# A change to a kernel

A Trainium2 kernel in raw Bass. Each change is traced through the code before it is run; then its result is given, and at the end why.

## The inputs

From the reference program:

~~~python
D_MODEL = 1024
BATCH = 1
SEQ = 512
DEPTH = 2
GRID_W = 64
CTX_LEN = 256
HEAD_DIM = 64
GROUP_W = D_MODEL // 4
N_HEADS = GROUP_W // HEAD_DIM
N_KV_HEADS = N_HEADS // 2
GQ = N_HEADS // N_KV_HEADS
KV_W = N_KV_HEADS * HEAD_DIM
IN_W = 5 * GROUP_W + 2 * (GROUP_W + 2 * KV_W)
SHORT_CONV = 3
CONF_CONV = 31
WINDOW = 128
Q_BLOCK = 128
N_EXPERTS = 16
EXPERT_FF = D_MODEL
CAPACITY_FACTOR = 2
ROPE_THETA = 10000.0
EPS = 1e-6
DEPTH_2 = 1
GDN_HEADS = 4
GDN_HEAD_DIM = 128
GDN_WIDTH = GDN_HEADS * GDN_HEAD_DIM
CONV_WIDTH = 4
CHUNK = 64
SWA_HEADS = 8
SWA_HEAD_DIM = 64
SWA_WIDTH = SWA_HEADS * SWA_HEAD_DIM
DILATED_CONFIGS = ((128, 1), (512, 4), (2048, 16))
BAND_BLOCK = 128
MIX_WIDTH = GDN_WIDTH + SWA_WIDTH
IN_SIZES = (3 * GDN_WIDTH, GDN_WIDTH, GDN_HEADS, GDN_HEADS, SWA_WIDTH, SWA_WIDTH, SWA_WIDTH)
IN_COLS = sum(IN_SIZES)
IN_SPLITS = tuple(int(c) for c in np.cumsum(IN_SIZES)[:-1])
D_FF = 2816
FFN_CONV_WIDTH = 3
RMS_EPS = 1e-6
L2_EPS = 1e-6
def setup_inputs(seed=0):
    out = dict(first_inputs(seed))
    for name, value in second_inputs(seed + 1).items():
        if name != "x":
            out[name + "_2"] = value
    return out
def setup_inputs(seed=0):
    import zlib
    import numpy as np
    out = dict(_drawn_inputs(seed))
    spreads = {}
    factors = {'ada_b': 2.932,
     'norm1_g': 6.313,
     'norm2_g': 6.537,
     'conv_b_b': 64.0,
     'conv_ln_g': 200.0,
     'conv_ln_b': 200.0,
     'sink': 8.0,
     'q_norm_g': 57.565,
     'k_norm_g': 179.969,
     'final_g': 4.461,
     'ln1_2': 3.564,
     'gdn_norm_2': 6.349,
     'ln2_2': 11.122,
     'ln_f_2': 21.485}
    for name, (base, spread) in spreads.items():
        noise = np.random.default_rng([zlib.crc32(name.encode()), seed]).standard_normal(out[name].shape)
        drawn = base * np.exp(spread * noise) if base else spread * noise
        out[name] = __import__('jax').numpy.asarray(drawn.astype(out[name].dtype))
    for name, factor in factors.items():
        out[name] = (out[name] * factor).astype(out[name].dtype)
    return out
~~~

## The kernel

This version passes the check below. Parts that the changes do not touch are left out, as marked.

~~~python
import numpy as np
import concourse.bass as bass
from concourse import mybir
from contextlib import ExitStack
F32 = mybir.dt.float32
F32R = mybir.dt.float32r
U32 = mybir.dt.uint32
ALU = mybir.AluOpType
ACT = mybir.ActivationFunctionType
AX = mybir.AxisListType
D = 1024
# ... lines 12 to 18 stand in the diff
V_C, V_CC = 0, 8
V_L = 16
V_ADA, V_N1, V_N2, V_CA, V_CB, V_CBB, V_LG, V_LB, V_LN = 0, 48, 56, 64, 70, 132, 134, 136, 138
V_LN1, V_LN2, V_CQ, V_FC = V_L + 2 * V_LN, V_L + 2 * V_LN + 8, V_L + 2 * V_LN + 16, V_L + 2 * V_LN + 64
NVEC = V_FC + 66
R_GDN, R_SINK, R_QK = 0, 128, 136
NROW = R_QK + 768
C_ID, C_ONE, C_MP, C_MN, C_IOTA, C_ROPE, C_LEV, C_CAU = 0, 128, 256, 384, 512, 576, 1088, 1984
C_TOK = 2112
BG_W = 36
NCONST = C_TOK + 6
# ... lines 30 to 50 left out
class Ring:
    def __init__(self, slots, freed):
        self.slots, self.freed, self.i = slots, freed, -1
    def take(self, *free):
        self.i += 1
        k, before = self.slots[self.i % len(self.slots)], {}
# ... lines 57 to 60 left out
        return k, [(done.sem, n) for done, n in before.items()]
def shaped(mem, off, dims):
    n = int(np.prod(dims))
    assert off + n <= mem.shape[1], (off, n)
    v = mem[:, off:off + n]
    if len(dims) == 1:
        return v
# ... lines 68 to 77 stand in the diff
        for k0, nj, c0, cw in halves:
            ld = dict(name=name, lead=lead, row=row + 128 * k0, col=col + c0, nj=nj, cw=cw, at=laid.get(name, 0),
# ... lines 80 to 93 stand in the diff
        for u in units:
            add("ada_w", (l,), 0, 8, u * 512, 512, "raw")
    ada(0, range(4))
    for l in range(2):
        first, start = len(loads), len(steps)
        for c0, cw in ((768, 512), (0, 512), (512, 256)):
            add("w_in", (l,), 0, 8, c0, cw, "f")
        for c0 in (1280, 1792):
# ... lines 102 to 107 left out
        for half in (0, 512):
            add("w_out", (l,), 0, 8, half, 512, "k")
        for e in range(17):
# ... lines 111 to 117 left out
            if e == 0:
                wide = len(loads) - (4 if l else 5)
# ... lines 120 to 122 left out
        for ld in loads[wide:]:
            ld["slots"] = (7, 8, 9, 4, 5, 6, 10, 0, 1, 2, 3) if l else (4, 5, 6, 8, 3, 12, 13, 9, 11, 1, 2, 0)
        for ld in loads[wide - (4 if l else 3):]:
            ld["expert"] = True
        if l == 0:
            last = len(loads)
# ... lines 129 to 131 left out
    for c0 in (0, 512, 1024):
        add("w_in2", (), 0, 8, c0, 512, "f")
    add("w_bg2", (), 0, 8, 0, BG_W, "f")
    for c0 in (2056, 2568):
        add("w_in2", (), 0, 8, c0, 512, "f")
    add("w_in2", (), 0, 8, 3080, 512, "k")
    add("w_in2", (), 0, 8, 1536, 512, "k")
    third, mix = len(loads), len(steps)
# ... lines 140 to 161 stand in the diff
        layer = ld["lead"][0] if "expert" in ld else layer
        if k >= NRING and (k, layer) not in fresh and not k in (4, 5, 6, 10):
            fresh.add((k, layer))
            ld["fresh"] = layer
        last[k] = ld
        for st in ld["steps"]:
# ... lines 168 to 177 stand in the diff
    ahead, done = [], 0
    for used in range(len(steps)):
        now = []
# ... lines 181 to 187 stand in the diff
                break
# ... lines 189 to 195 stand in the diff
    return (max(0, t - 1), min(4, t + 2)) if m == 0 else (0, 4)
def groups(m, t, h):
    b0, b1 = span(m, t)
    return (2 * (b1 - b0 + 2) + 3) // 4
def attention_plan(l, need_ctx):
    T = 6
    items = [(m, t, h) for m in range(2) for t in range(T if need_ctx else 4) for h in (0, 2, 1, 3)]
    parts = [0, 1] if need_ctx else [0]
    units = [(0, u) for u in range(4, 12)] + [(1, u) for u in EARLY] if need_ctx else []
    plan, keys, now = [], [], [0]
# ... lines 206 to 253 left out
    pairs = len(items) // 2
# ... lines 255 to 309 left out
    for _ in later:
# ... lines 311 to 313 left out
    parts = (0, 1) if need_ctx else (0,)
# ... lines 315 to 317 left out
def experts_plan(need_ctx):
    T = 6 if need_ctx else 4
    plan, late, work = [], [], []
    picked, routed, sent, done, given, spreads = set(), set(), [], {}, set(), set()
# ... lines 322 to 372 left out
        for half in range(2):
# ... lines 374 to 387 left out
        for _ in range((2, 0)[q] if need_ctx else (0, 2)[q]):
# ... lines 389 to 433 left out
    plan = []
# ... lines 435 to 488 left out
def program(nc, vecs, rows, frow, heads, consts, hconst, bias, x, ctxt, ada_w, w_in, w_out, router,
            w_gate, w_up, w_down, w_in2, w_bg2, w_out2, w_gate2, w_up2, w_down2, out):
    with ExitStack() as es:
# ... lines 492 to 495 left out
        VEC = sb("VEC", 128, NVEC)
        ROW = sb("ROW", 128, NROW)
        CON = sb("CON", 128, NCONST)
        RT_W = sb("ROUTER", 128, 2, 8, 32)
        X = sb("X", 128, 6, D)
        RING = sb("RING", 128, NRING, 2048)
        with nc.sbuf_tensor("WHL", [128, 2, NQ, 1024], F32R) as WHL:
            WH, WL = WHL[:, 0, :, :], WHL[:, 1, :, :]
        WIDE = sb("WIDE", 128, 3, 2048)
# ... lines 505 to 514 left out
        with nc.sbuf_tensor("AS", [128, 15360], F32R) as AS:
            pass
        AR = sb("AR", 128, 15360)
        with nc.sbuf_tensor("RR", [128, 12288], F32R) as RR:
            pass
        RF = sb("RF", 128, 12288)
        VECY, TM0, TM1 = sb("VECY", 128, 1024)[:, :], sb("TM0", 128, 512)[:, :], sb("TM1", 128, 512)[:, :]
        PS = es.enter_context(nc.psum_tensor("PS", [128, 4096], F32))
# ... lines 523 to 531 left out
        weights_in = [sem(f"weights_in{i}") for i in range(NRING + 11)]
        P, A, V, G = Done(pe), Done(act), Done(dve), Done(pool)
        N_CONSTS = 16 * 3
        def ar(off, *dims):
            return shaped(AR, off, dims)
        def rf(off, *dims):
            return shaped(RF, off, dims)
        def asp(off, *dims):
# ... lines 540 to 546 stand in the diff
            n = ld["nj"] * ld["cw"]
            return weights_at[ld["name"]][ld["at"]:ld["at"] + 128 * n].rearrange("(p n) -> p n", n=n)
        def landing(ld):
            if ld["slot"] < NRING:
                b = RING[:, ld["slot"], :]
            elif ld["slot"] == NRING:
                b = X[:, 4:6, :].rearrange("p a b -> p (a b)")
            elif ld["slot"] < NRING + 4:
                b = WIDE[:, ld["slot"] - NRING - 1, :]
            else:
                b = (rf(8192, 2048), rf(10240, 2048), ar(4096, 2048), rf(6144, 2048), ar(2048, 2048),
                     *(X[:, t:t + 2, :].rearrange("p a b -> p (a b)") for t in (0, 2)))[ld["slot"] - NRING - 4]
            return b[:, 0:ld["nj"] * ld["cw"]]
        def load_buffer(ld):
# ... lines 561 to 568 stand in the diff
            return PS[:, 512 * k[0]:512 * k[-1] + 512]
        def score(l, i, wl):
# ... lines 571 to 582 left out
        AB, CH, UB, SG = ar(6144, 2, 768), ar(7680, 2, 768), ar(9216, 2, 768), ar(10752, 2, 768)
# ... lines 584 to 634 left out
        HTH2, HTL2 = rr(0, 8, 512), rr(4096, 8, 512)
# ... lines 636 to 645 left out
        WF, XS = WIDE[:, :, :].rearrange("p a b -> p (a b)"), X[:, 4:6, :].rearrange("p a b -> p (a b)")
# ... lines 647 to 656 left out
        RW, NWT = ar(8192, 4, 4, 128), ar(6144, 4, 512)
        ST, VNS, OS = AT[:, 0, :], [AT[:, 1, :], AT[:, 2, :]], [AT[:, 3, :], CMS[0]]
        YAT = rf(2048, 4, 512)
        YH2 = [asp(512 * j, 512) for j in range(4)] + [rr(8192 + 512 * j, 512) for j in range(4)]
# ... lines 661 to 675 stand in the diff
                            ).then_inc(tokens_in[t // 2], 16)
            e.dma_start(X[:, 4:6, :], ctxt.rearrange("(t p) d -> p t d", p=128)).then_inc(tokens_in[2], 16)
            for ld in loads:
                if "consts" in ld:
                    e.dma_start(CON[:, C_MP:NCONST], consts[:, C_MP:NCONST]).then_inc(consts_in, 16)
                    e.dma_start(ROW[:, :], rows.to_broadcast([128, NROW])).then_inc(consts_in, 16)
# ... lines 682 to 699 left out
                if ld["after"] is not None:
                    e.wait_ge(pe, P["w", ld["after"]])
                if ld["before"] is not None:
                    for st in ld["before"]["steps"]:
                        if st["raw"]:
                            e.wait_ge(pe, P["w", st["i"]])
                        elif st["pool"]:
# ... lines 707 to 712 stand in the diff
                        e.wait_ge(sums_out, 16 * 6)
                    elif layer == 0 and ld["slot"] in (9, 11):
# ... lines 715 to 718 left out
                    elif ld["slot"] != NRING:
                        e.wait_ge(pe, P["pv", 1, 31])
                e.dma_start(landing(ld), in_dram(ld)).then_inc(weights_in[ld["slot"]], 16)
            for t in range(4):
                e.wait_ge(dve, V["out", t])
                e.dma_start(out[128 * t:128 * t + 128, :], HN3[:, t, :]).then_inc(stored, 16)
            e.wait_ge(stored, 64)
        def tensor(e):
            todo, freed = iter(steps), {}
            every = Ring([(i,) for i in range(8)], freed)
            def bank(ring, key, *free):
                k, before = ring.take(*free)
                for s, n in before:
                    e.wait_ge(s, n)
                where[key] = k
                return held(*key)
            def weights():
                st = next(todo)
                if st["raw"]:
                    ld = loads[st["load"]]
                    e.wait_ge(weights_in[ld["slot"]], 16 * ld["n"])
                    return st, load_buffer(ld), None
                if st["pool"]:
                    e.wait_ge(pool, G["lo", st["i"]])
                else:
                    e.wait_ge(dve, V["lo", st["i"]])
                return (st, *halves(st))
# ... lines 746 to 750 left out
            def ada(ring, l, u, q):
# ... lines 752 to 759 left out
                st, w, _ = weights()
# ... lines 761 to 763 left out
            def turn_tiles(hn, key, name, free, features=range(8), tiles=range(4)):
                if tiles[0] == 0:
                    for j in features:
                        bank(every, name(j), free(j))
                for t in tiles:
                    e.wait_ge(dve, V["hn", key, t])
                    for j in features:
                        ins = e.transpose(held(*name(j))[:, 128 * t:128 * t + 128], hn[:, t, 128 * j:128 * j + 128], IDN)
                        if t == 3:
                            ins.then_inc(pe, P(name(j)))
# ... lines 774 to 780 left out
            def project(l, need_ctx):
                parts = [(0, 0, 512)] + ([(1, 512, 256)] if need_ctx else [])
# ... lines 783 to 949 left out
            def route(l, need_ctx):
                T = 6 if need_ctx else 4
# ... lines 952 to 992 left out
                def tokens(a, xs, st, w, begin, end):
                    for i in range(4):
                        j, r = st["k0"] + i, 64 * (i % 2)
                        ins = e.matmul(a[r:r + 64, :], xs[:, j, 0:64], w[:, i, :], start=begin and i < 2, stop=end and i > 1)
                    return ins
# ... lines 998 to 1097 left out
            def columns(names, fresh=None, ring=every):
                for c, name in enumerate(names):
                    st, h, lo = weights()
                    o = bank(ring, name[1], (name[0], name[1]))
                    for j in range(8):
                        if c == 0 and fresh is not None:
                            e.wait_ge(dve, V[fresh, j])
                        e.matmul(o, h[:, j, :], HTH2[:, j, :], start=j == 0, stop=False)
                        e.matmul(o, h[:, j, :], HTL2[:, j, :], start=False, stop=False)
                        ins = e.matmul(o, lo[:, j, :], HTH2[:, j, :], start=False, stop=j == 7)
                    ins.then_inc(pe, P(("w", st["i"]), name[1]))
            def tokens(ring, name, on, k, n, hi, lo_, nt=4, steps=1, only=None, held_steps=None):
                held_steps = held_steps or [weights() for _ in range(steps)]
                for t in range(nt) if only is None else (only,):
                    if n == 0:
                        bank(ring, (*name, t), (on, (*name, t)))
                    o, z = held(*name, t), slice(128 * t, 128 * t + 128)
                    for m, (st, h, lo) in enumerate(held_steps):
                        for i in range(2):
                            j = n + 2 * m + i
                            e.matmul(o, hi(j)[:, z], h[:, i, :], start=j == 0, stop=False)
                            e.matmul(o, hi(j)[:, z], lo[:, i, :], start=False, stop=False)
                            ins = e.matmul(o, lo_(j)[:, z], h[:, i, :], start=False, stop=j == k - 1)
                        names = [(*name, t)] if n + 2 * m == k - 2 else []
                        if t == nt - 1:
                            ins.then_inc(pe, P(("w", st["i"]), *names))
                        elif names:
                            ins.then_inc(pe, P(*names))
# ... lines 1126 to 1314 left out
            st, h, lo = weights()
            o = bank(every, ("bg",), (A, ("beta",)), (V, ("graw",)))
            for j in range(8):
                for n, (w, x_) in enumerate(((h, HTH2), (h, HTL2), (lo, HTH2))):
# ... lines 1319 to 1322 left out
            for half in range(2):
                for n in range(4 * (1 - half), 8 - 4 * half, 2):
# ... lines 1325 to 1344 stand in the diff
                for st in next(todo):
                    if st["raw"]:
# ... lines 1347 to 1361 stand in the diff
                elif q == 2:
# ... lines 1363 to 1365 left out
                    e.activation(ROW4, held("ada", l, u), ACT.Copy).then_inc(act, A(("adarow", l, u)))
            def preload(fn, c):
                e.activation(SM[0:1, c:c + 1], CON[0:1, C_ONE:C_ONE + 1], fn)
            def square(dst, key, t, src, c):
                e.activation(dst, src[:, t, :], ACT.Square, accum_out=SM[:, c + t:c + t + 1]).then_inc(act, A(("ss", key, t)))
            def root(key, t, c):
                e.wait_ge(dve, V["ms", key, t])
                e.activation(SM[:, c + t:c + t + 1], SM[:, c + t:c + t + 1], ACT.Sqrt).then_inc(act, A(("rms", key, t)))
            def normalise(dst, key, ready, first=0):
                for t, (sm, n) in enumerate(ready, first):
                    e.wait_ge(sm, n)
                    square(dst[:, t, :], key, t, X, 0)
                    if t > first:
                        root(key, t - 1, 6)
                root(key, first + len(ready) - 1, 6)
# ... lines 1381 to 1395 left out
            def project(l, need_ctx):
                parts = [(0, 0, 512)] + ([(1, 512, 256)] if need_ctx else [])
# ... lines 1398 to 1548 left out
            def route(l, need_ctx):
                T = 6 if need_ctx else 4
# ... lines 1551 to 1648 left out
            def tokens(k):
                for n in range(0, k, 2):
                    weights()
            def columns(names, fin):
                for name in names:
                    weights()
                    fin(name)
# ... lines 1656 to 1802 left out
            for l in range(2):
                need_ctx = l == 0
                T = 6 if need_ctx else 4
# ... lines 1806 to 1854 left out
            e.activation(AZ, AZ, ACT.Exp, scale=-1.0).then_inc(act, A(("gexp",)))
# ... lines 1856 to 1859 left out
            tokens(8)
            tokens(6)
            preload(ACT.Sqrt, 504)
            normalise(HN3, "2c", [(dve, V["mix2", 1, t]) for t in range(4)])
# ... lines 1864 to 1900 stand in the diff
                    weights()
# ... lines 1902 to 1918 left out
            def mean_square(key, t, c=0):
                e.wait_ge(act, A["ss", key, t])
                e.tensor_scalar(SM[:, 6 + t:7 + t], SM[:, t:t + 1], 1.0 / D, EPS, ALU.mult, ALU.add).then_inc(dve, V(("ms", key, t)))
            def scaled(dst, key, t, gain=None):
                rs = SM[:, 6 + t:7 + t]
                e.wait_ge(act, A["rms", key, t])
# ... lines 1925 to 1939 left out
            def normalise(dst, key, n):
                for t in range(n):
                    mean_square(key, t)
                    if t:
                        scaled(dst, key, t - 1)
                scaled(dst, key, n - 1)
# ... lines 1946 to 1951 left out
            def project(l, need_ctx):
                parts = [(0, 0, 512)] + ([(1, 512, 256)] if need_ctx else [])
# ... lines 1954 to 1956 left out
                def convolve_some():
                    for s, tap in pieces[:each]:
                        t0, n = ((0, 512), (512, 256))[s]
# ... lines 1960 to 1967 left out
                        else:
                            j, i = tap
                            d, w = j - 15, vb + V_CB + 2 * j + i
                            lo, hi = max(0, -d), min(n, n - d)
# ... lines 1972 to 2208 left out
            def route(l, need_ctx):
                T = 6 if need_ctx else 4
# ... lines 2211 to 2220 left out
                    e.tensor_copy(PARTS[:, 512:768], held("parts", l, 1)[:, 0:256]).then_inc(dve, V(("parts", l, 1)))
# ... lines 2222 to 2254 left out
                e.tensor_tensor(PO[both, :], PO[both, :], MK[both, :], ALU.mult).then_inc(dve, V(("places", l)))
# ... lines 2256 to 2379 left out
            def tokens(name, k, residual=False, key=None, gain=None, later=0):
                for n in range(0, k - 2 * later, 2):
                    weights()
                if residual:
                    for t in range(4):
                        z = slice(512 * name[-1], 512 * name[-1] + 512)
                        e.wait_ge(pe, P[(*name, t)])
                        e.tensor_tensor(X[:, t, z], held(*name, t), X[:, t, z], ALU.add).then_inc(dve, V((*name, t)))
                        if key and name[-1]:
                            if gain is not None and t == 2:
                                e.wait_ge(rows_in, 32)
                            behind(HN3, key, t, 3, gain)
                for _ in range(later):
                    weights()
# ... lines 2394 to 2484 left out
                        e.tensor_tensor(AT[:, h, :], held("kk", h), WS[h], ALU.mult).then_inc(dve, V(("kkd", h)))
# ... lines 2486 to 2564 left out
            for l in range(2):
                need_ctx = l == 0
                T = 6 if need_ctx else 4
# ... lines 2568 to 2633 left out
            e.tensor_tensor_scan(GR, RESET, GR, 0.0, ALU.mult, ALU.add).then_inc(dve, V(("g",)))
            between()
# ... lines 2636 to 2673 stand in the diff
                rt, src = RTD[t], QKV[:, t, 512 + 64 * h0:512 + 384]
                sv = src.rearrange("p (h d) -> p h d", d=64)
# ... lines 2676 to 2679 left out
                e.tensor_tensor(sv, sv, SSD[:, t, h0:6].unsqueeze(2).to_broadcast([128, 6 - h0, 64]), ALU.mult
                                ).then_inc(pool, G())
                e.wait_ge(pool, G.n)
                e.tensor_tensor(src, src, ROW[:, R_QK + 384 * l + 64 * h0:R_QK + 384 * l + 384], ALU.mult
                                ).then_inc(pool, G())
                e.wait_ge(pool, G.n)
                if t < 4:
                    co = C_ROPE + 128 * t
                    cos = CON[:, co:co + 64].unsqueeze(1).to_broadcast([128, 6, 64])
                    e.tensor_tensor(T1.rearrange("p (h d) -> p h d", d=64), sv, cos, ALU.mult).then_inc(pool, G())
# ... lines 2690 to 2692 left out
                    for b_ in range(2):
                        for a_ in range(2):
                            sn = n5[:, a_, b_, :].unsqueeze(1).to_broadcast([128, 6, 16])
                            e.tensor_tensor(o5[:, :, a_, b_, :], s5[:, :, a_, 1 - b_, :], sn, ALU.mult).then_inc(pool, G())
                e.wait_ge(pool, G.n)
# ... lines 2698 to 2711 left out
            for l in range(2):
                need_ctx = l == 0
                nt = 6 if need_ctx else 4
# ... lines 2715 to 2765 left out
            for what, *k in plan2:
                if what in ("col", "tok", "early"):
                    weights()
                elif what == "values":
# ... lines 2770 to 2772 left out
                    e.tensor_tensor(VTOK[:, t, :, :], VTOK[:, t, :, :], by_token(BC, t), ALU.mult).then_inc(pool, G())
                elif what == "keys":
                    t, = k
                    e.wait_ge(act, A["tok", t, 4])
                    e.tensor_tensor(RW[:, t, :, :], KTOK[:, t, :, :], by_token(BC, t), ALU.mult).then_inc(pool, G())
                    e.wait_ge(pool, G.n)
                    e.wait_ge(act, A["eg",])
                    e.tensor_tensor(RW[:, t, :, :], RW[:, t, :, :], by_token(EG, t), ALU.mult).then_inc(pool, G(("rw", t)))
                elif what == "kdec":
                    t, = k
                    e.wait_ge(act, A["kdc",])
                    e.tensor_tensor(KTOK[:, t, :, :], KTOK[:, t, :, :], by_token(KDC, t), ALU.mult).then_inc(pool, G(("kdec", t)))
                elif what == "causal":
# ... lines 2786 to 2788 left out
                    e.tensor_tensor(d3, d3, cau, ALU.mult).then_inc(pool, G(("causal", h)))
                elif what == "mask":
                    n, h = k
                    mk = CON[:, C_LEV + 128 * n:C_LEV + 128 * n + 128].unsqueeze(1).to_broadcast([128, 4, 128])
                    if n == 1:
                        e.wait_ge(dve, V["qdec", h])
                    else:
                        e.wait_ge(pe, P["cm", n - 1, h])
# ... lines 2797 to 2803 stand in the diff
            done.again()
        block = es.enter_context(nc.Block())
        @block.sync
        def _(e):
            sync(e)
        @block.tensor
        def _(e):
            tensor(e)
        @block.scalar
        def _(e):
            scalar(e)
        @block.vector
        def _(e):
            vector(e)
        @block.gpsimd
        def _(e):
# ... lines 2820 to 2861 left out
def as_loaded(weights):
    loads, size = weight_steps()[0], {}
    for ld in loads:
        size[ld["name"]] = ld["at"] + 128 * ld["nj"] * ld["cw"]
    out = {name: np.empty(size[name], np.float32) for name in weights}
    for ld in loads:
        nj, cw, name = ld["nj"], ld["cw"], ld["name"]
# ... lines 2869 to 2917 left out
~~~

## The check

Each version is built for the chip and then run in the instruction-level simulator with its race detector on. The run must end, and the outputs must be finite and agree with the reference within bounds. A version can fail by a data race, a semaphore race, a deadlock, NaN or inf, wrong values, a read of memory that it has not written, or a refusal by the build. The simulator fills memory that was never written with NaN and refuses most reads of bytes that still belong to an earlier tile.

## Change 1, to the kernel above

~~~diff
--- before.py
+++ after.py
@@ -12,7 +12,8 @@
 NRING = 3
 NQ = 3
 LOOK = 2
-FFN = ((0, 1536), (1536, 2816))
+FFN = ((0, 8), (8, 16), (16, 22))
+SEVEN = (1, 2, 6, 5, 7, 3, 4)
 COLUMNS = (6, 7, 8, 9, 0, 1, 2, 3, 4, 5)
 NEG = -1.0e30
 EPS = 1e-6
@@ -68,10 +69,27 @@
     names = "abcd"[:len(dims)]
     return v.rearrange(f"p ({' '.join(names)}) -> p {' '.join(names)}", **dict(zip(names[1:], dims[1:])))
 EARLY, LATE = (0, 1, 2, 3, 7, 8, 9, 10, 11), (4, 5, 6)
+def ffn_plan():
+    plan = []
+    for part, (t0, t1) in enumerate(FFN):
+        for u in range(t0 // 2, t1 // 2):
+            plan += [("w",), ("gate", 2 * u), ("sum", u, 1), ("sum", u, 2), ("conv", 2 * u)]
+            if u == 0:
+                plan += [("other",), ("operand", 6), ("operand", 5)]
+            plan += [("silu", 2 * u), ("w",), ("gate", 2 * u + 1), ("sum", u, 3), ("sum", u, 4), ("conv", 2 * u + 1)]
+            if u == 0:
+                plan += [("operand", 7), ("operand", 4)]
+            for p in SEVEN:
+                plan += [("w",), ("product", u, p)]
+                plan += {1: [("E", u)], 2: [("silu", 2 * u + 1), ("C11", u)], 6: [("U2", u)], 7: [("UB", u), ("C22", u)],
+                         4: [("UC", u), ("gu", u)]}.get(p, [])
+            plan += [("gh", u), ("gl", u)]
+        plan += [("down", part, 0), ("down", part, 1)]
+    return plan
 def weight_steps():
     loads, steps, laid = [], [], {}
     def add(name, lead, row, nk, col, w, mode):
-        if mode == "f":
+        if mode in "fu":
             halves = [(0, 8, c, min(256, w - c)) for c in range(0, w, 256)]
         else:
             halves = [(k, min(4, nk - k), 0, w) for k in range(0, nk, 4)]
@@ -80,14 +98,20 @@
                       steps=[], slots=(0, 1, 2))
             laid[name] = ld["at"] + 128 * nj * cw
             loads.append(ld)
-            if mode == "raw":
+            sums = {}
+            if mode == "u":
+                k_, c_ = {1: 0, 2: 4, 4: 4}, {1: 0, 2: 0, 4: 128}
+                sums = dict(enumerate({1: 0, 2: 0, 4: 0, 5: 1, 6: 2, 7: 3, 3: 4}[p] for p in SEVEN))
+                parts = [((slice(k_.get(p, 0), k_.get(p, 0) + 4), slice(c_.get(p, 0), c_.get(p, 0) + 128)), 0, 4, 0) for p in SEVEN]
+            elif mode == "raw":
                 parts = [(None, k0, nj, 0)]
             elif mode == "f":
                 parts = [((slice(0, 8), slice(c, min(c + 128, cw))), 0, 8, c0 + c) for c in range(0, cw, 128)]
             else:
                 parts = [((slice(j, j + 2), slice(0, cw)), k0 + j, 2, 0) for j in range(0, nj, 2)]
-            for part, kk, n, cc in parts:
-                st = dict(i=len(steps), load=len(loads) - 1, raw=mode == "raw", part=part, k0=kk, n=n, c0=cc)
+            for m, (part, kk, n, cc) in enumerate(parts):
+                st = dict(i=len(steps), load=len(loads) - 1, raw=mode == "raw", part=part, k0=kk, n=n, c0=cc, sum=sums.get(m, 0),
+                          single=mode == "u", low=mode == "u" and m in (1, 6) or mode == "f" and cc % 256 == 128)
                 ld["steps"].append(st)
                 steps.append(st)
     def ada(l, units):
@@ -140,22 +164,24 @@
     for half in (0, 512):
         for k0 in (512, 0) if half == 0 else (0, 512):
             add("w_out2", (), k0, 4, half, 512, "k")
-    for r0, r1 in FFN:
-        for c0 in range(r0, r1, 512):
-            for wt in ("w_gate2", "w_up2"):
-                add(wt, (), 0, 8, c0, min(512, r1 - c0), "f")
+    last_block, ffn = len(loads), len(steps)
+    for t0, t1 in FFN:
+        for u in range(t0 // 2, t1 // 2):
+            add("w_gate2", (), 0, 8, 256 * u, 256, "f")
+            add("w_up2", (), 0, 8, 256 * u, 256, "u")
+            loads[-1]["unit"] = u
         for half in (0, 512):
-            add("w_down2", (), r0, (r1 - r0) // 128, half, 512, "k")
-    for ld in loads[third:]:
-        ld["slots"] = (0, 1, 2, 3)
+            add("w_down2", (), 128 * t0, t1 - t0, half, 512, "k")
+    for n, ld in enumerate(loads[third:]):
+        ld["slots"] = (0, 1, 2, 3) if n < last_block - third else (0, 1, 2)
     for st in steps[mix:mix + LOOK + 1]:
         st["behind"] = True
     turn, slots, last, count = -1, (), {}, {}
-    q, last_q, nq, wide, split = -1, {}, 0, None, None
+    q, last_q, nq, wide, split = 0, {}, 0, None, None
     layer, fresh = None, set()
     for ld in loads:
         new = ld["slots"] != slots and slots[:3] != ld["slots"][:3]
-        turn, slots = (0 if new or ld is loads[third] else turn + 1), ld["slots"]
+        turn, slots = (0 if new or ld is loads[third] or ld is loads[last_block] else turn + 1), ld["slots"]
         k = slots[turn % len(slots)]
         count[k] = count.get(k, 0) + 1
         ld.update(slot=k, n=count[k], before=last.get(k), after=split if k in (4, 5, 6, 10) else None)
@@ -168,10 +194,12 @@
             if st["raw"]:
                 wide = st["i"] if k in (4, 5, 6) or "expert" in ld and layer == 0 else wide
                 continue
-            q = (q + 1) % NQ
-            st.update(q=q, after=wide, before=last_q.get(q), pool=nq % 2 == 1)
-            split, last_q[q] = st["i"], st
-            nq += 1
+            q = (q if st["single"] else q + q % 2) % (2 * NQ)
+            mine = (q,) if st["single"] else (q, q + 1)
+            st.update(q=q, after=wide, before=max((last_q[h] for h in mine if h in last_q), key=lambda b: b["i"], default=None),
+                      pool=st["low"] if "unit" in ld or ld["name"] == "w_gate2" else nq % 2 == 1)
+            last_q.update({h: st for h in mine})
+            split, q, nq = st["i"], q + len(mine), nq + 1
     next(ld for ld in loads if ld["slot"] == NRING)["rows"] = True
     next(ld for ld in loads if ld["slot"] == NRING and ld["lead"][0])["sums"] = True
     next(ld for ld in loads[third:] if ld["slot"] == NRING)["scratch"] = True
@@ -181,7 +209,7 @@
         if used in (start, mix):
             ahead.append(steps[used:used + LOOK + 1])
             done = used + LOOK + 1
-        while done < len(steps) and done <= used + LOOK:
+        while done < len(steps) and (done <= used + LOOK if done < ffn else steps[done]["before"]["i"] < used):
             if used < mix <= done:
                 break
             if not steps[done]["raw"] and steps[done]["after"] is not None and used <= steps[done]["after"]:
@@ -189,7 +217,8 @@
             now.append(steps[done])
             done += 1
         ahead.append(now)
-    return loads, steps, ahead
+    n = len(ahead) - (len(steps) - ffn)
+    return loads, steps, ahead, ahead[:n] + [[]] + ahead[n:-1]
 def span(m, t):
     if t >= 4:
         return 0, 0
@@ -540,7 +569,7 @@
             return shaped(AS, off, dims)
         def rr(off, *dims):
             return shaped(RR, off, dims)
-        loads, steps, ahead = weight_steps()
+        loads, steps, ahead, low_ahead = weight_steps()
         weights_at = dict(ada_w=ada_w, w_in=w_in, w_out=w_out, w_gate=w_gate, w_up=w_up, w_down=w_down, w_in2=w_in2, w_bg2=w_bg2,
                           w_out2=w_out2, w_gate2=w_gate2, w_up2=w_up2, w_down2=w_down2)
         def in_dram(ld):
@@ -561,8 +590,12 @@
             return landing(ld).rearrange("p (j n) -> p j n", j=ld["nj"])
         def halves(st):
             nj, cw = st["n"], st["part"][1].stop - st["part"][1].start
-            h, lo = WH[:, st["q"], 0:nj * cw], WL[:, st["q"], 0:nj * cw]
+            z = slice(512 * st["q"], 512 * st["q"] + nj * cw)
+            h, lo = (w[:, :, :].rearrange("p a b -> p (a b)")[:, z] for w in (WH, WL))
             return h.rearrange("p (j n) -> p j n", j=nj), lo.rearrange("p (j n) -> p j n", j=nj)
+        def unsplit(st):
+            js, cs = st["part"]
+            return SUMS[st["sum"] - 1] if st["sum"] else load_buffer(loads[st["load"]])[:, js, cs]
         where = {}
         def held(*key):
             k = where.get(key, (0,))
@@ -661,15 +694,21 @@
         YL2 = [asp(4096 + 512 * j, 512) for j in range(4)] + [rr(10240 + 512 * j, 512) for j in range(4)]
         plan2 = second_plan()
         HN3 = ar(11264, 4, 1024)
-        GH, GL = asp(0, 12, 512), asp(6144, 12, 512)
-        GS = [ar(12288 + 512 * i, 512) for i in range(6)]
+        GH, GL = asp(0, 8, 512), asp(4096, 8, 512)
+        GS = [ar(8192 + 1024 * i, 1024) for i in range(3)]
+        XF = ar(0, 8, 512)
+        R11, R12, R21, R22 = (XF[:, 4 * k:4 * k + 4, 256 * t:256 * t + 256] for k in range(2) for t in range(2))
+        TQ = {p: ar(4096 + 1024 * n, 4, 256) for n, p in enumerate((5, 6, 7, 4))}
+        OTHER = {5: (RR, 8192), 6: (RR, 10240), 7: (AS, 11264), 4: (AS, 13312)}
+        OPERAND = {p: tuple(shaped(t, o + 1024 * n, (4, 256)) for n in range(2)) for p, (t, o) in OTHER.items()}
+        OPERAND.update({p: tuple(t[:, 4 * k:4 * k + 4, 256 * h:256 * h + 256] for t in (HTH2, HTL2))
+                        for p, k, h in ((1, 0, 0), (2, 1, 0), (3, 1, 1))})
+        SUMS = [shaped(XS, 512 * i, (4, 128)) for i in range(4)]
+        E1, Q = TM0[:, 0:256], CON[:, C_MP:C_MP + 1792]
+        Q_U2, Q_U4, Q_UB = Q[:, 1024:1280], Q[:, 1280:1536], Q[:, 1280:1792]
+        plan3 = ffn_plan()
         heads2 = [(h, qt) for h in range(8) for qt in range(4)]
         tiles4 = [slice(128 * t, 128 * t + 128) for t in range(4)]
-        def ffn_plan():
-            for part, (r0, r1) in enumerate(FFN):
-                for c0 in range(r0, r1, 512):
-                    nt = min(4, (r1 - c0) // 128)
-                    yield part, r0, [(c0 // 128 + c, (c0 - r0) // 128 + c) for c in range(nt)]
         def sync(e):
             for t in (0, 2):
                 e.dma_start(X[:, t:t + 2, :], x[128 * t:128 * t + 256, :].rearrange("(t p) d -> p t d", p=128)
@@ -707,6 +746,8 @@
                             e.wait_ge(pool, G["lo", st["i"]])
                         else:
                             e.wait_ge(dve, V["lo", st["i"]])
+                    if "unit" in ld["before"]:
+                        e.wait_ge(pool, G["sum", ld["before"]["unit"], 4])
                 if "fresh" in ld:
                     layer = ld["fresh"]
                     if layer == 0 and ld["slot"] in (3, 12, 13):
@@ -1325,20 +1366,38 @@
                     turn = 4 * (1 - half)
                     tokens(every, ("mix2", half), V, 8, n, lambda j: YH2[(j + turn) % 8], lambda j: YL2[(j + turn) % 8])
             tokens(every, ("mix2", 1), V, 8, 4, lambda j: YH2[j], lambda j: YL2[j], 4, 2)
-            turn_tiles(HN3, "2c", lambda j: ("x3T", j), lambda j: (V, ("x3T", j)))
-            for part, r0, pairs in ffn_plan():
-                columns([(V, ("gate", f)) for f, _ in pairs], "x3T")
-                columns([(V, ("gu", f)) for f, _ in pairs])
-                if pairs[-1][0] == FFN[part][1] // 128 - 1:
-                    nf = (FFN[part][1] - r0) // 128
-                    for half in range(2):
-                        last = 4 * (part == half == 1)
-                        for n in range(0, nf - last, 2):
-                            if half == 0:
-                                e.wait_ge(dve, V["gl", r0 // 128 + n + 1])
-                            tokens(every, ("down2", part, half), V, nf, n, lambda j: GH[:, j, :], lambda j: GL[:, j, :])
-                        if last:
-                            tokens(every, ("down2", part, half), V, nf, nf - 4, lambda j: GH[:, j, :], lambda j: GL[:, j, :], 4, 2)
+            turn_tiles(HN3, "2c", lambda j: ("x3T", j), lambda j: (A, ("xf", j)) if j > 1 else (V, ("x3T", j)))
+            places = {1: ("p1", 0), 2: ("pa", 0), 6: ("pa", 256), 5: ("pb", 0), 7: ("pb", 256), 3: ("pc", 0), 4: ("pc", 256)}
+            frees = {1: (A, "E"), 2: (V, "U2"), 5: (V, "C22"), 3: (V, "UC")}
+            for what, *k in plan3:
+                if what == "gate":
+                    columns([(V, ("gate", k[0]))], "x3T" if k[0] == 0 else None)
+                elif what == "product":
+                    u, p = k
+                    st, h, lo = weights()
+                    name, c0 = places[p]
+                    if p in frees:
+                        on, done = frees[p]
+                        bank(every, (name, u), (on, (done, u)))
+                    o = held(name, u)[:, c0:c0 + 256]
+                    if u == 0 and p > 3:
+                        e.wait_ge(dve, V["operand", p])
+                    xh, xl = OPERAND[p]
+                    for j in range(4):
+                        e.matmul(o, h[:, j, :], xh[:, j, :], start=j == 0, stop=False)
+                        e.matmul(o, h[:, j, :], xl[:, j, :], start=False, stop=False)
+                        ins = e.matmul(o, lo[:, j, :], xh[:, j, :], start=False, stop=j == 3)
+                    ins.then_inc(pe, P(("w", st["i"]), ("product", u, p)))
+                elif what == "down":
+                    part, half = k
+                    t0, t1 = FFN[part]
+                    last = 4 * (half and part + 1 == len(FFN))
+                    for n in range(0, t1 - t0 - last, 2):
+                        if half == 0:
+                            e.wait_ge(dve, V["gl", (t0 + n) // 2])
+                        tokens(every, ("down2", part, half), V, t1 - t0, n, lambda j: GH[:, j, :], lambda j: GL[:, j, :])
+                    if last:
+                        tokens(every, ("down2", part, half), V, t1 - t0, t1 - t0 - 4, lambda j: GH[:, j, :], lambda j: GL[:, j, :], 4, 2)
         def scalar(e):
             todo = iter(ahead)
             def weights():
@@ -1347,15 +1406,17 @@
                         continue
                     ld = loads[st["load"]]
                     h, _ = halves(st)
-                    js, cs = st["part"]
                     if st["before"] is not None:
                         e.wait_ge(pe, P["w", st["before"]["i"]])
                     if st["after"] is not None:
                         e.wait_ge(pe, P["w", st["after"]])
                     if "behind" in st:
                         e.wait_ge(dve, V["y2", 7])
-                    e.wait_ge(weights_in[ld["slot"]], 16 * ld["n"])
-                    e.activation(h, load_buffer(ld)[:, js, cs], ACT.Copy).then_inc(act, A(("hi", st["i"])))
+                    if st["sum"]:
+                        e.wait_ge(pool, G["sum", ld["unit"], st["sum"]])
+                    else:
+                        e.wait_ge(weights_in[ld["slot"]], 16 * ld["n"])
+                    e.activation(h, unsplit(st), ACT.Copy).then_inc(act, A(("hi", st["i"])))
             def ada(l, u, q):
                 if q < 2:
                     weights()
@@ -1864,37 +1925,51 @@
             tokens(2)
             e.dma_start(VECY, frow[1:2, :].to_broadcast([128, D])).then_inc(rows_in, 16)
             split2(HTH2, "x3T", V_LN2)
+            for j in range(2, 8):
+                e.activation(XF[:, j, :], held("x3T", j), ACT.Copy, scale=VEC[:, V_LN2 + j:V_LN2 + j + 1]).then_inc(act, A(("xf", j)))
             preload(ACT.Silu, 504)
-            slot = 0
-            for part, r0, pairs in ffn_plan():
-                for n, (f, _) in enumerate(pairs):
+            for what, *k in plan3:
+                if what == "w":
                     weights()
-                    g_ = GS[(slot + n) % 6]
+                elif what == "down":
+                    tokens(FFN[k[0]][1] - FFN[k[0]][0])
+                elif what == "operand":
+                    p, = k
+                    if p in (5, 6):
+                        e.wait_ge(pool, G["other", p])
+                    else:
+                        e.wait_ge(dve, V["other", p])
+                    e.activation(OPERAND[p][0], TQ[p], ACT.Copy).then_inc(act, A(("operand", p)))
+                elif what == "E":
+                    u, = k
+                    e.wait_ge(pe, P["product", u, 1])
+                    if u:
+                        e.wait_ge(dve, V["U2", u - 1])
+                    e.activation(E1, held("p1", u)[:, 0:256], ACT.Copy).then_inc(act, A(("E", u)))
+                elif what == "silu":
+                    f, = k
+                    g_ = GS[f // 2 % 3][:, 512 * (f % 2):512 * (f % 2) + 512]
                     e.wait_ge(dve, V["gate", f])
                     e.activation(g_, g_, ACT.Silu).then_inc(act, A(("gsilu", f)))
-                for n, (f, fl) in enumerate(pairs):
-                    weights()
-                    e.wait_ge(dve, V["gu", f])
-                    if part and f == FFN[1][0] // 128:
-                        e.wait_ge(pe, P["down2", 0, 1, 3])
-                    e.activation(GH[:, fl, :], GS[(slot + n) % 6], ACT.Copy).then_inc(act, A(("gh", f)))
-                slot += len(pairs)
-                if pairs[-1][0] == FFN[part][1] // 128 - 1:
-                    nf = (FFN[part][1] - r0) // 128
-                    for half in range(2):
-                        tokens(nf)
+                elif what == "gh":
+                    u, = k
+                    part = next(n for n, (t0, t1) in enumerate(FFN) if 2 * u < t1)
+                    fl = 2 * u - FFN[part][0]
+                    e.wait_ge(dve, V["gu", u])
+                    if part and fl == 0:
+                        e.wait_ge(pe, P["down2", part - 1, 1, 3])
+                    e.activation(GH[:, fl:fl + 2, :], GS[u % 3].rearrange("p (a b) -> p a b", a=2), ACT.Copy).then_inc(act, A(("gh", u)))
             preload(ACT.Sqrt, 504)
-            normalise(HN3, "2d", [(dve, V["down2", 1, 1, t]) for t in range(4)])
+            normalise(HN3, "2d", [(dve, V["down2", 2, 1, t]) for t in range(4)])
         def vector(e):
-            todo = iter(ahead)
+            todo = iter(low_ahead)
             def weights():
                 for st in next(todo):
                     if st["raw"] or st["pool"]:
                         continue
                     h, lo = halves(st)
-                    js, cs = st["part"]
                     e.wait_ge(act, A["hi", st["i"]])
-                    e.tensor_tensor(lo, load_buffer(loads[st["load"]])[:, js, cs], h.bitcast(F32), ALU.subtract
+                    e.tensor_tensor(lo, unsplit(st), h.bitcast(F32), ALU.subtract
                                     ).then_inc(dve, V(("lo", st["i"])))
             def ada(l, u, q):
                 if q < 2:
@@ -2636,38 +2711,73 @@
             for half in range(2):
                 tokens(("mix2", half), 8, True, "2c", None, half)
             split2(HTH2, HTL2, "x3T", V_LN2)
-            slot = 0
-            for part, r0, pairs in ffn_plan():
-                for n, (f, _) in enumerate(pairs):
+            for what, *k in plan3:
+                if what == "w":
                     weights()
-                    g_ = GS[(slot + n) % 6]
+                elif what == "down":
+                    part, half = k
+                    tokens(("down2", part, half), FFN[part][1] - FFN[part][0], True, "2d" if part + 1 == len(FFN) else None, VECY)
+                elif what == "conv":
+                    f, = k
+                    g_ = GS[f // 2 % 3][:, 512 * (f % 2):512 * (f % 2) + 512]
                     e.wait_ge(pe, P["gate", f])
-                    e.wait_ge(dve, V.n)
                     convolve(g_, ("gate", f), 3, lambda j: VEC[:, V_FC + 22 * j + f:V_FC + 22 * j + f + 1])
-                for n, (f, fl) in enumerate(pairs):
-                    weights()
-                    g_ = GS[(slot + n) % 6]
-                    e.wait_ge(pe, P["gu", f])
-                    e.wait_ge(act, A["gsilu", f])
-                    e.tensor_tensor(g_, held("gu", f), g_, ALU.mult).then_inc(dve, V(("gu", f)))
-                    e.wait_ge(act, A["gh", f])
-                    e.tensor_tensor(GL[:, fl, :], g_, GH[:, fl, :].bitcast(F32), ALU.subtract).then_inc(dve, V(("gl", f)))
-                slot += len(pairs)
-                if pairs[-1][0] == FFN[part][1] // 128 - 1:
-                    nf = (FFN[part][1] - r0) // 128
-                    for half in range(2):
-                        tokens(("down2", part, half), nf, True, "2d" if part else None, VECY)
+                elif what == "other":
+                    e.wait_ge(act, A["xf", 7])
+                    e.tensor_tensor(TQ[7], R22, R12, ALU.subtract).then_inc(dve, V(("other", 7)))
+                    e.wait_ge(pool, G["other", 6])
+                    e.tensor_tensor(TQ[4], R21, TQ[6], ALU.subtract).then_inc(dve, V(("other", 4)))
+                elif what == "operand":
+                    p, = k
+                    e.wait_ge(act, A["operand", p])
+                    e.tensor_tensor(OPERAND[p][1], TQ[p], OPERAND[p][0].bitcast(F32), ALU.subtract).then_inc(dve, V(("operand", p)))
+                elif what == "C11":
+                    u, = k
+                    e.wait_ge(pe, P["product", u, 2])
+                    e.wait_ge(act, A["E", u])
+                    if u:
+                        e.wait_ge(dve, V["gu", u - 1])
+                    e.tensor_tensor(Q[:, 0:256], held("pa", u)[:, 0:256], E1, ALU.add).then_inc(dve, V(("C11", u)))
+                elif what == "U2":
+                    u, = k
+                    e.wait_ge(pe, P["product", u, 6])
+                    e.tensor_tensor(Q_U2, held("pa", u)[:, 256:512], E1, ALU.add).then_inc(dve, V(("U2", u)))
+                elif what == "UB":
+                    u, = k
+                    e.wait_ge(pe, P["product", u, 7])
+                    e.wait_ge(dve, V["U2", u])
+                    e.tensor_tensor(Q_UB.rearrange("p (a b) -> p a b", a=2), held("pb", u).rearrange("p (a b) -> p a b", a=2),
+                                    Q_U2.unsqueeze(1).to_broadcast([128, 2, 256]), ALU.add).then_inc(dve, V(("UB", u)))
+                elif what == "C22":
+                    u, = k
+                    e.wait_ge(dve, V["UB", u])
+                    e.tensor_tensor(Q[:, 768:1024], held("pb", u)[:, 256:512], Q_U4, ALU.add).then_inc(dve, V(("C22", u)))
+                elif what == "UC":
+                    u, = k
+                    e.wait_ge(pe, P["product", u, 4])
+                    e.tensor_tensor(Q[:, 256:768], held("pc", u), Q_UB, ALU.add).then_inc(dve, V(("UC", u)))
+                elif what == "gu":
+                    u, = k
+                    e.wait_ge(act, A["gsilu", 2 * u + 1])
+                    e.wait_ge(dve, V["UC", u])
+                    e.tensor_tensor(GS[u % 3], Q[:, 0:1024], GS[u % 3], ALU.mult).then_inc(dve, V(("gu", u)))
+                elif what == "gl":
+                    u, = k
+                    part = next(n for n, (t0, t1) in enumerate(FFN) if 2 * u < t1)
+                    fl = 2 * u - FFN[part][0]
+                    e.wait_ge(act, A["gh", u])
+                    e.tensor_tensor(GL[:, fl:fl + 2, :], GS[u % 3].rearrange("p (a b) -> p a b", a=2), GH[:, fl:fl + 2, :].bitcast(F32),
+                                    ALU.subtract).then_inc(dve, V(("gl", u)))
         def gpsimd(e):
-            todo = iter(ahead)
+            todo = iter(low_ahead)
             def weights(n=1):
                 for _ in range(n):
                     for st in next(todo):
                         if st["raw"] or not st["pool"]:
                             continue
                         h, lo = halves(st)
-                        js, cs = st["part"]
                         e.wait_ge(act, A["hi", st["i"]])
-                        e.tensor_tensor(lo, load_buffer(loads[st["load"]])[:, js, cs], h.bitcast(F32), ALU.subtract
+                        e.tensor_tensor(lo, unsplit(st), h.bitcast(F32), ALU.subtract
                                         ).then_inc(pool, G(("lo", st["i"])))
             def turn(l, t, need_ctx):
                 h0 = 0 if (t < 4 or need_ctx) else 4
@@ -2797,7 +2907,42 @@
                     e.tensor_tensor(CMS[h].rearrange("p (t i) -> p t i", i=128),
                                     AT[:, h, :].rearrange("p (t i) -> p t i", i=128), mk, ALU.mult
                                     ).then_inc(pool, G(("cm", n, h)))
-            weights(8 + 44 + 2 * 6 + 2 * 5)
+            weights(8)
+            of_unit = {ld["unit"]: ld for ld in loads if "unit" in ld}
+            def low_done(st):
+                if st["pool"]:
+                    e.wait_ge(pool, G["lo", st["i"]])
+                else:
+                    e.wait_ge(dve, V["lo", st["i"]])
+            for st in [ld for ld in loads if ld["slot"] == NRING][-1]["steps"]:
+                low_done(st)
+            for j in range(2):
+                e.wait_ge(dve, V["x3T", j])
+                e.tensor_tensor(XF[:, j, :], HTH2[:, j, :].bitcast(F32), HTL2[:, j, :].bitcast(F32), ALU.add).then_inc(pool, G(("xf", j)))
+            e.wait_ge(act, A["xf", 3])
+            e.wait_ge(pool, G["xf", 1])
+            e.tensor_tensor(TQ[5], R12, R11, ALU.subtract).then_inc(pool, G(("other", 5)))
+            e.wait_ge(act, A["xf", 7])
+            e.wait_ge(pool, G["other", 5])
+            e.tensor_tensor(TQ[6], R22, TQ[5], ALU.subtract).then_inc(pool, G(("other", 6)))
+            for what, *k in plan3:
+                if what == "w":
+                    weights()
+                elif what == "down":
+                    weights((FFN[k[0]][1] - FFN[k[0]][0]) // 2)
+                elif what == "sum":
+                    u, i = k
+                    ld = of_unit[u]
+                    b = load_buffer(ld)
+                    l11, l21, l12, l22 = (b[:, 4 * k_:4 * k_ + 4, 128 * f:128 * f + 128] for k_ in range(2) for f in range(2))
+                    o, a, c, op = ((SUMS[0], l21, l22, ALU.add), (SUMS[1], SUMS[0], l11, ALU.subtract),
+                                   (SUMS[2], l11, l21, ALU.subtract), (SUMS[3], l12, SUMS[1], ALU.subtract))[i - 1]
+                    e.wait_ge(weights_in[ld["slot"]], 16 * ld["n"])
+                    if u:
+                        low_done(next(st for st in of_unit[u - 1]["steps"] if st["sum"] == i))
+                    if i in (2, 4):
+                        e.wait_ge(pool, G["sum", u, i // 2])
+                    e.tensor_tensor(o, a, c, op).then_inc(pool, G(("sum", u, i)))
         for engine in (sync, tensor, scalar, vector, gpsimd):
             engine(Counting())
         for done in (P, A, V, G):
~~~

### Trace

1. The diff, hunk by hunk.
 - `FFN` becomes three parts in feature tiles (8, 8, 6). `SEVEN` orders seven products.
 - `ffn_plan()` lists one shared order for the tensor, scalar, vector and gpsimd engines. Mode "u" makes seven single-half steps per `w_up2` load.
 - Loads from `last_block` on use ring slots 0, 1, 2. `q` now counts 6 halves of 512. Lookahead in the FFN follows `before`, and `low_ahead` is one list late.
 - `halves`/`unsplit` index by half, or read `SUMS` in `XS`.
 - GH, GL, GS, XF, TQ, OPERAND, E1 (TM0) and Q (CON 256..2048) are placed.
 - sync waits additionally on `G["sum", unit, 4]`.
 - tensor, scalar, vector and gpsimd loops are rewritten around `plan3`.

2. Algebra. The pool builds S1=l21+l22, S2=S1-l11, S3=l11-l21, S4=l12-S2. The operands are TQ5=R12-R11, TQ6=R22-TQ5, TQ7=R22-R12, TQ4=R21-TQ6. Mode "u" pairs p=1 with (k 0:4, c 0), p=2 with (k 4:8, c 0) and p=4 with (k 4:8, c 128); sums 1 to 4 go to p=5, 6, 7, 3. Then C11=P1+P2, U2=P1+P6, UB=[U2+P5, U2+P7], C22=P7+U4 and UC=[P3+U4, P4+U3]. TQ4 has the flipped sign, so the plus on P4 is right. Q[0:1024] holds C11, C12, C21, C22, which is two features of 512 tokens, matching GS. Closed: the formula is right.

3. Half slots. A unit takes g0, g1 (two halves each) and seven singles, 11 halves, aligned to 12, so the layout repeats. With s the step of p=1 and g0 at half 0: p1 half 4, p2 half 5, p6 half 0, p5 half 1, p7 half 2, p3 half 3, p4 half 4. By `steps[done]["before"]["i"] < used`, ACT splits p1, p2 at s-2, p6, p5 at s-1, p7, p3 at s, p4 at s+1. Next g0 follows at s+4, g1 at s+6. Low halves come one call later, still before PE needs them: p7's at s+1, used at s+4.

4. Deadlock? At its call s-1 ACT waits for sums 1 and 2, which the pool issues after its call s-2. At s it waits for sums 3 and 4, issued after the pool's call s-1. Those sums wait on the load and on `low_done` of unit u-1. No cycle appears. Call counts agree: 99 unit steps plus 8+8+6 down steps on each engine. Closed.

5. Space and overlap. The scopes suggest AS shares bytes with AR, and RR with RF. XF is 0..4096, TQ 4096..8192, GS 8192..11264, OTHER for 7 and 4 11264..15360 over HN3. GH 0..4096 and GL 4096..8192 cover XF and TQ. Does gh(0) overwrite XF too early? It waits `V["gu", 0]`, which follows DVE's last XF read in "other", and ACT has passed `G["other", 6]`. GL(0) over TQ5 follows DVE's wait on `G["other", 6]`. Closed.

6. SUMS in XS: the pool runs `low_done` over the last slot-3 load before writing them. Each later rewrite waits for the low half of the same sum in unit u-1. The up buffer is reloaded after `G["sum", ..., 4]`. Closed.

7. PSUM bank reuse. x3T frees banks 2..7 on `A["xf", j]` only, while DVE also reads them. PE passes every `V["x3T", j]` inside gate 0 before p1 takes bank 2 of that sequence, so both readers are done. p1 is freed by E, pa by U2, pb by C22, pc by UC, each its last reader. Closed for reuse.

8. Who writes XF before its first reads? Rows 2..7 are ACT's: `for j in range(2, 8): ... A(("xf", j))`. Rows 0 and 1 are the pool's: `e.tensor_tensor(XF[:, j, :], HTH2..., HTL2..., ALU.add).then_inc(pool, G(("xf", j)))`. R12 is `XF[:, 0:4, 256:512]`, so it contains both pool rows.
 Pool: other 5 waits `A["xf", 3]` and `G["xf", 1]`, good. Other 6 waits `A["xf", 7]` and `G["other", 5]`, good.
 DVE: "other" is `e.wait_ge(act, A["xf", 7])`, then `e.tensor_tensor(TQ[7], R22, R12, ALU.subtract)`, and only afterwards `e.wait_ge(pool, G["other", 6])`. TQ7 therefore reads rows 0 and 1 with no direct wait on `G["xf", 0]` or `G["xf", 1]`.

9. Does another route order it? DVE's plan begins "w", "conv" 0, "other".
 - DVE's "w" at the first FFN step takes the inserted empty list, so no wait.
 - "conv" 0 waits `P["gate", 0]`. PE gate 0 waits `V["x3T", j]` and the low half of g0. g0 has cc=0, so `low` is false and that half is DVE's, not the pool's.
 - ACT reaches xf 7 before its plan loop; the printed waits on the pool, `G["other", p]` and `G["sum", ...]`, all come later in that loop.
 - Earlier pool low halves of the mix block were signalled before the pool wrote XF.
 No printed edge leads from the pool's XF writes to TQ7. `V["x3T", 1]` starts the pool write but nothing reports its end to DVE. In time the pool probably finishes during gate 0, but that is timing, not an order. The Trainium skill's overview says that engines run in parallel and synchronize only through semaphores. This is an unordered write and read of `XF[:, 0:2, 256:512]`. The body of `convolve` is left out, but its call names only the gate key and taps.

10. A second place: pa. Product 2 writes columns 0:256, product 6 columns 256:512 of the same bank. C11 reads `held("pa", u)[:, 0:256]` after product 2. Product 6 is absent from `frees`, so takes no bank wait, and its low half was made on DVE at call s, before C11. So PE may write pa while DVE reads it. The Trainium skill's PSUM page says that two engines on one bank and quadrant collide even at disjoint columns. This stands as a second unordered pair, in every unit.

11. ACT's xf reads of x3T banks 2..7 carry no wait on DVE's own read of the same bank in split2. ACT runs through all eight first, so an overlap is only possible; weaker than steps 8 and 10.

12. Remaining DVE chains: UB waits U2, C22 waits UB, gu waits UC, gl waits gh. E1 is rewritten after `V["U2", u-1]`. Q lies on masks and rope tables whose printed uses all precede the FFN. The pool's new operands are all SBUF. Closed.

13. Weighing: values and schedule hold, and no cycle was found. The missing pool wait before TQ7 is met first, in unit 0, and is unordered on every schedule; the pa bank conflict follows at C11. The forecast is a data race reported by the detector.

Verdict before the run: it fails with a data race (chance of passing: 8 in 100).

### Result

The version failed with a data race.

~~~text
PsumBankConflict: PSUM bank conflict (core 0): DVE READ(PS) and the earlier Activation READ(PS) both use PSUM bank 4, partitions 0-31, and nothing orders them: the earlier instruction is Activation instruction #1595 and engine DVE is only synchronized with Activation instructions through #1589.
Prior Instruction I-18078 : ACT Activation out=[dt.float32@AR_set+1024:[[15360, 128], [1, 512]]] in=[dt.float32@PS_set+2048:[[4096, 128], [1, 512]], 0, dt.float32@VEC_set+302:[[422, 128], [1, 1]], 0] func=ActivationFunctionType.Copy  update:S[act_done]++1
Current Instruction I-23572 : DVE TensorScalarPtr wait:S[act_done]>=1563 out=[dt.float32r@RR_set+5120:[[12288, 128], [1, 512]]] in=[dt.float32@PS_set+2048:[[4096, 128], [1, 512]], dt.float32@VEC_set+302:[[422, 128], [1, 1]], dt.float32@RR_set+1024:[[12288, 128], [1, 512]]] op0=AluOpType.mult reverse0=False op1=AluOpType.subtract reverse1=False apply_transpose=False is_tensor_scalar_addr=False is_scalar_tensor_tensor=True is_tensor_tensor_scan=False negate_second_output=False  update:S[dve_done]++1
~~~

## Trying a fix

Step 11 found it: bank 4 holds `x3T` 2, Activation #1595 writes XF row 2 (`AR_set+1024`), and DVE writes HTL2 row 2 (`RR_set+5120`). ACT must wait for `V["x3T", j]`. Steps 8 and 10 need a pool wait before TQ7 and `V["C11", u]` before product 6.

~~~diff
--- before.py
+++ after.py
@@ -1381,4 +1381,6 @@
                         bank(every, (name, u), (on, (done, u)))
                     o = held(name, u)[:, c0:c0 + 256]
+                    if p == 6:
+                        e.wait_ge(dve, V["C11", u])
                     if u == 0 and p > 3:
                         e.wait_ge(dve, V["operand", p])
@@ -1927,4 +1929,5 @@
             split2(HTH2, "x3T", V_LN2)
             for j in range(2, 8):
+                e.wait_ge(dve, V["x3T", j])
                 e.activation(XF[:, j, :], held("x3T", j), ACT.Copy, scale=VEC[:, V_LN2 + j:V_LN2 + j + 1]).then_inc(act, A(("xf", j)))
             preload(ACT.Silu, 504)
@@ -2725,4 +2728,5 @@
                 elif what == "other":
                     e.wait_ge(act, A["xf", 7])
+                    e.wait_ge(pool, G["xf", 1])
                     e.tensor_tensor(TQ[7], R22, R12, ALU.subtract).then_inc(dve, V(("other", 7)))
                     e.wait_ge(pool, G["other", 6])
~~~

Each second reader or writer now starts after the first has reported completion. No cycle appears: DVE's `x3T` work needs only ACT's earlier high halves, the pool's `xf` needs `V["x3T", 1]`, and C11 needs products 1 and 2 plus splits that do not depend on product 6. No semaphore count changes. The remaining risk is a fault the first stop hid, in the left-out `convolve`, whose preceding `V.n` wait was removed, or in the final values. A pass is more likely than not. Chance of passing: 66 in 100.

The patched version passed the check.

The pass confirms that the bank pair is ordered and that the three waits together bring no deadlock. It does not show that steps 8 and 10 needed theirs, since no run tested either alone. The patched version was not run on a chip. The patch cures the fault and gives up three overlaps: ACT's copies with DVE's `x3T` work on the same bank, product 6 with C11, and TQ7 with the pool's writes of XF rows 0 and 1. The forecast's account of DVE's `x3T` work rests on the left-out body of `split2`.

## Why change 1 failed

The deciding rule is in the Trainium skill's PSUM page: ScalarE and VectorE reads of one bank and quadrant raised `PSUM_COLLISION` and mostly returned wrong data. Before the change, the printed lines have no later ACT reader of those banks, so DVE's wait for ACT's high half sufficed. A chip is harmed whenever the two reads overlap; whether they do in a given run depends on timing, which was not measured.

The trace in hindsight. The reported cause was ranked last: step 11 found the pair, while the forecast rested on steps 8 and 10.

Step 11: "weaker than steps 8 and 10" is false. ACT finishing its eight splits does not wait for DVE, so the pair is as unordered as the others.

Step 13: "The missing pool wait before TQ7 is met first" is false. The bank 4 pair comes first, in `split2`, before `plan3` begins.

Step 7 numbers the banks by their place in the `x3T` sequence. By the message, which puts feature 2 in bank 4, features 2 to 7 lie in physical banks 4 to 7, 0 and 1; the argument on reuse holds.

Steps 8 and 10 are neither confirmed nor refuted by the message. Step 9 leaned on `convolve`, whose body is left out.

To carry over. When a change adds a second reader of a PSUM bank on another engine, check that, where both touch the same quadrant, one of the two reads waits for the other's completion, in either order: two reads on ScalarE and VectorE conflict as well, and an order within one engine does not cover the other.
